# A change to a kernel

A Trainium2 kernel in Tile. Each change is traced through the code before it is run; then its result is given, and at the end why.

## The inputs

From the reference program:

~~~python
D_MODEL = 1024
BATCH = 1
SEQ = 256
DEPTH = 1
CTX_LEN = 256
GRID_W = 64
H_A = 4
DK_A = 128
DV_A = 128
C_A = H_A * DV_A
SHORT_CONV = 5
CHUNK = 64
H_B = 8
N_B = 64
C_B = H_B * N_B
LORA_W = 64
LORA_A = 64
LORA_G = 128
A_COLS = 4 * C_A + 4 * H_A
B_COLS = 3 * C_B + 2 * LORA_W + 2 * LORA_A + LORA_G
IN_COLS = A_COLS + B_COLS + 2 * D_MODEL
N_GROUPS = 4
EXPERTS_PER_GROUP = 8
N_EXPERTS = N_GROUPS * EXPERTS_PER_GROUP
TOP_K = 2
D_EXPERT = 256
NORM_EPS = 1e-6
LNX_EPS = 1e-5 * N_B
kernel_name = 'hybrid_gdn_rwkv7_hmoe_dit_block'
~~~

The reference program's inputs, by name, type and shape:

~~~text
x: float32 [1, 256, 1024]
c: float32 [1, 1024]
ctx: float32 [1, 256, 1024]
c_ctx: float32 [1024]
ada_w: float32 [1, 1024, 6144]
ada_b: float32 [1, 6144]
norm_mix_g: float32 [1, 1024]
norm_ffn_g: float32 [1, 1024]
w_in: float32 [1, 1024, 6032]
gdn_conv: float32 [1, 5, 1536]
gdn_a_log: float32 [1, 2, 4]
gdn_dt_bias: float32 [1, 2, 4]
gdn_onorm_g: float32 [1, 128]
rwkv_mu: float32 [1, 1920]
rwkv_w0: float32 [1, 2, 512]
rwkv_w2: float32 [1, 2, 64, 512]
rwkv_a0: float32 [1, 2, 512]
rwkv_a2: float32 [1, 2, 64, 512]
rwkv_g2: float32 [1, 128, 512]
rwkv_k_k: float32 [1, 512]
rwkv_k_a: float32 [1, 512]
rwkv_r_k: float32 [1, 8, 64]
rwkv_lnx_g: float32 [1, 512]
rwkv_lnx_b: float32 [1, 512]
w_o_a: float32 [1, 512, 1024]
w_o_b: float32 [1, 512, 1024]
w_out: float32 [1, 1024, 1024]
router_grp: float32 [1, 1024, 4]
router_grp_b: float32 [1, 4]
router_exp: float32 [1, 1024, 32]
router_exp_b: float32 [1, 32]
moe_w_gate: float32 [1, 4, 8, 1024, 256]
moe_w_up: float32 [1, 4, 8, 1024, 256]
moe_w_down: float32 [1, 4, 8, 256, 1024]
final_norm_g: float32 [1024]
~~~

## The kernel

This version passes the check below. Parts that the changes do not touch are left out, as marked.

~~~python
import math
from contextlib import ExitStack
import numpy as np
import concourse.bass as bass
import concourse.tile as tile
from concourse import mybir
F32 = mybir.dt.float32
F32R = mybir.dt.float32r
AF = mybir.ActivationFunctionType
ALU = mybir.AluOpType
AX = mybir.AxisListType
PSUM = bass.MemoryType.PSUM
DRAM = bass.MemoryType.DRAM
P = 128
D = 1024
KD = 8
L = 256
W0 = 64
R0 = 4
C = 64
NH = 4
HB = 8
NE = 32
F = 256
CAP = 32
LIM = CAP
EC = math.exp(-0.5)
EPS = 1e-6
LNEPS = 1e-5 * 64
PAR = {}
_off = 0
for _n, _w in (("g1", 8), ("adab", 16), ("mu", 15), ("w0", 8), ("a0", 8), ("kk", 4), ("ka", 4), ("rk", 4),
               ("lg", 4), ("lb", 4), ("conv", 60), ("og", 1), ("alog", 1), ("dtb", 1), ("am", 1), ("bm", 1)):
    PAR[_n] = (_off, _w)
    _off += _w
NPAR = _off
CST = {}
# ... lines 38 to 44 stand in the diff
def constants():
    c = np.zeros((P, NCST), np.float32)
    def put(n, a):
        o, w = CST[n]
        a = np.asarray(a, np.float32)
        c[:a.shape[0], o:o + w] = a.reshape(a.shape[0], w)
    p = np.arange(P)
    put("ident", np.eye(P))
    put("bd", (p[:, None] // 64 == p[None] // 64))
    put("ones", np.ones((P, P)))
    j = p[:, None] % 64
    i = np.arange(64)[None]
    strict = (j < i) * 1.0
    incl = (j <= i) * 1.0
    put("mka", -strict)
    put("mks", strict)
    put("nms", np.where(j < i, 0.0, -1e30))
    put("nmi", np.where(j <= i, 0.0, -1e30))
    half = p // 64
    mr = np.zeros((P, 2, 2, 64))
    for d in range(2):
        mr[:, d] = (np.where(half == d, -1.0, 1.0)[:, None] * incl)[:, None]
    put("mkr", mr)
    put("rst", np.broadcast_to((np.arange(512) % 64 != 0) * 1.0, (P, 512)))
    sc = np.zeros((64, 8))
    dg = np.zeros((64, 8, 8))
    for d in range(2):
        for h in range(NH):
            sc[32 * d + h, h] = 1
            sc[32 * d + 4 + h, 4 + h] = 1
            dg[32 * d + h, d * NH + h, :] = 1
    put("selc", sc)
# ... lines 77 to 84 stand in the diff
    def __init__(self, ctx, tc, A, dbg=None):
        self.nw = NB["w"]
        self.ctx, self.tc, self.nc, self.A, self.dbg = ctx, tc, tc.nc, A, dbg or {}
    def mm(self, out, lhsT, rhs, start=True, stop=True):
        return self.nc.tensor.matmul(out, lhsT, rhs, start=start, stop=stop)
    def tr(self, out, in_):
        self.nc.tensor.transpose(out, in_, self.cst("ident"))
    def tt(self, out, a, b, op=ALU.mult, eng=None):
        (eng or self.nc.vector).tensor_tensor(out=out, in0=a, in1=b, op=op)
    def ts(self, out, a, s1, op0, s2=None, op1=None, eng=None):
        kw = {} if op1 is None else {"op1": op1}
        (eng or self.nc.vector).tensor_scalar(out=out, in0=a, scalar1=s1, scalar2=s2, op0=op0, **kw)
    def stt(self, out, a, s, b, op0, op1, eng=None):
        (eng or self.nc.vector).scalar_tensor_tensor(out=out, in0=a, scalar=s, in1=b, op0=op0, op1=op1)
    def act(self, out, in_, func=AF.Copy, **kw):
        return self.nc.scalar.activation(out=out, in_=in_, func=func, **kw)
    def copy(self, out, in_, which):
        return self.act(out, in_) if which % 2 else self.nc.vector.tensor_copy(out, in_)
    def move(self, out, in_, eng):
        if eng == "A":
            self.act(out, in_)
        else:
            (self.nc.vector if eng == "V" else self.nc.gpsimd).tensor_copy(out, in_)
# ... lines 108 to 110 left out
    def cst(self, n, rows=P):
        o, w = CST[n]
        return self.cs[0:rows, o:o + w]
    def par(self, n, i=0, rows=P):
        o, w = PAR[n]
        return self.pr[0:rows, o + i:o + i + 1]
    def parw(self, n, rows=P):
        o, w = PAR[n]
        return self.pr[0:rows, o:o + w]
    @staticmethod
    def t(pool, name, *dims, tag=None, bufs=1, w=None, rows=P, dt=F32):
        n = int(np.prod(dims))
        t = pool.tile([rows, w or n], dt, tag=tag or name, bufs=bufs, name=name)[:, 0:n]
        if len(dims) > 1:
            names = "abcdef"[:len(dims)]
            t = t.rearrange(f"p ({' '.join(names)}) -> p {' '.join(names)}", **dict(zip(names, dims)))
        return t
    def e(self, name, *dims, rows=P):
        return self.t(self.pe, name, *dims, tag="e", bufs=NB["e"], w=520, rows=rows)
    def rt(self, name, *dims):
        return self.t(self.prt, name, *dims, tag="rt", bufs=NB["rt"], w=520)
    def psum(self, tag, name="ps"):
        b, w = PSB[tag]
        return (self.ps2 if tag in ("sc", "ch") else self.ps).tile([P, w], F32, tag=tag, bufs=b, name=name)
    def alt(self, *tags, name="ps"):
        self.turn = getattr(self, "turn", 0) + 1
        return self.psum(tags[self.turn % len(tags)], name)
    def rsq(self, out, ps, n, eps_i=0):
        self.act(out, ps, AF.Ln, scale=1.0 / n, bias=self.eps[0:out.shape[0], eps_i:eps_i + 1])
        self.act(out, out, AF.Exp, scale=-0.5)
    def setup(self):
        nc, A, ctx, tc = self.nc, self.A, self.ctx, self.tc
        self.cp = ctx.enter_context(tc.tile_pool(name="const", bufs=1))
        self.dp = ctx.enter_context(tc.tile_pool(name="dscr", bufs=1, space=DRAM))
        self.psx, self.psy = ExitStack(), ExitStack()
        self.ps = self.psx.enter_context(tc.tile_pool(name="ps", bufs=1, space=PSUM))
        self.ps2 = self.psy.enter_context(tc.tile_pool(name="ps2", bufs=1, space=PSUM, side="right"))
        self.cs = self.cp.tile([P, NCST], F32, name="cs")
        self.pr = self.cp.tile([P, NPAR], F32, name="pr")
        nc.scalar.dma_start(self.pr, A["par"])
        nc.scalar.dma_start(self.cs, A["cst"])
        self.eps = self.cp.tile([P, 2], F32, name="eps")
        for i, v in enumerate((EPS, LNEPS)):
            nc.gpsimd.memset(self.eps[:, i:i + 1], v)
        self.mhalf = self.cp.tile([P, 1], F32, name="mhalf")
# ... lines 156 to 167 stand in the diff
        nc.scalar.dma_start(raw, self.A["cT"])
        self.sc = self.cp.tile([P, KD, 32], F32, name="silc")
        nc.gpsimd.memset(self.sc, 0.0)
        self.act(sg, raw, AF.Tanh, scale=0.5)
        self.ts(raw, raw, 0.5, ALU.mult)
        self.stt(self.sc[:, :, 0:2], sg, 1.0, raw, ALU.add, ALU.mult)
        self.mod = self.cp.tile([P, 2, 2, 8], F32, name="mod")
    def spread(self, out, row, x, rows=slice(0, 64)):
        for i in range(2):
            self.mm(out, self.idr[rows, row:row + 1].to_broadcast([rows.stop - rows.start, out.shape[0]]), x[i][rows],
                    start=i == 0, stop=i == 1)
    def both(self, out, sel, h):
        for i in range(2):
# ... lines 181 to 192 stand in the diff
        for r in range(2):
            self.tt(m[:, :, r], pv[:, :, r], par("adab", 2), ALU.add)
            self.stt(m[:, 1, r], m[:, 1, r], 1.0, par("g1", 1)[:, 0], ALU.add, ALU.mult)
    def ada_rest(self, i, tags):
        b, q = divmod(i, 4)
# ... lines 198 to 204 stand in the diff
            self.tt(self.arow[b], self.arow[b], ps, ALU.add)
    def ada_rows(self, b):
        if b == 0:
            self.ascr = self.dp.tile([8, 512], F32, name="adascr")
        br = self.e("abr", 512)
        self.nc.gpsimd.memset(br, 0.0)
        for g in range(4):
            c0 = 2 * D + b * 2048 + g * 512
            self.nc.sync.dma_start(br[32 * g:32 * g + 1, :], self.A["ada_b"][:, c0:c0 + 512])
        self.tt(br, br, self.arow[b], ALU.add)
        for g in range(4):
            self.nc.sync.dma_start(self.ascr[4 * b + g:4 * b + g + 1, :], br[32 * g:32 * g + 1, :])
        self.adascr = self.ascr.rearrange("r n -> (r n)").unsqueeze(0)
    def split(self, hi, lo, x, eng=None):
        self.act(hi, x)
        self.tt(lo, x, hi.bitcast(F32), ALU.subtract, eng=eng or self.nc.gpsimd)
    def make_u(self, raw, pool):
        nc, A = self.nc, self.A
        self.u = self.t(pool, "u", KD, 2, L, tag="c8")
        xr = [self.t(raw, f"xr{i}", KD, L) for i in range(2)]
        xv = A["xT"].rearrange("(k p) n -> p k n", p=P)
        pss = [self.psum("gc", name="ssq") for _ in range(2)]
        for k in range(0, KD, 2):
            for s in range(2):
                x = xr[s][:, k:k + 2, :]
                nc.scalar.dma_start(x, xv[:, k:k + 2, s * L:(s + 1) * L])
                sq = self.e("sq", 2, L)
                self.tt(sq, x, x, eng=nc.gpsimd if s else None)
                for i in range(2):
                    self.mm(pss[s][:, 0:L], self.cst("ones"), sq[:, i, :], start=(k + i == 0),
                            stop=(k + i == KD - 1))
        rs = self.e("rsu", 2, L)
        for s in range(2):
            self.act(rs[:, s, :], pss[s][:, 0:L], AF.Ln, scale=1.0 / D, bias=self.eps[:, 0:1])
        self.act(rs, rs, AF.Exp, scale=-0.5)
        for k in range(KD):
            if k % 4 == 0:
                self.ada_first(k // 4, raw)
            for s in range(2):
                x = xr[s][:, k, :]
                sh, sc = (self.mod[:, i, 1 - s, k:k + 1] for i in range(2))
                self.stt(x, x, sc, rs[:, s, :], ALU.mult, ALU.mult)
                self.act(self.u[:, k, s, :], x, AF.Identity, bias=sh)
    def prefetch(self, ins, name):
        self.lastld = ins.ins
        self.npre += NB["pf"][name]
# ... lines 251 to 253 left out
    def more(self, n, after=None):
# ... lines 255 to 261 left out
    def piece(self, n, i, q, c=0, m=None, cs=None):
        e = 4 * q + i
        src = self.A[n][e].rearrange("p k c -> p (k c)")
        if (n, e) not in self.ew:
            self.ew[n, e] = self.ep[n, e % NSLOT[n]].tile([P, src.shape[1]], F32, tag=f"{n}{e % NSLOT[n]}", name=n)
        w, s = self.ew[n, e], slice(512 * c, 512 * (c + m) if m else None)
        if cs:
            w, src, s = w.rearrange("p (k c) -> p k c", c=D)[:, :, cs], self.A[n][e][:, :, cs], slice(None)
        return self.nc.sync.dma_start(w[:, s], src[:, s]).ins
    def wraw(self):
        return self.t(self.pw, "w", 512, bufs=self.nw)
    def whalf(self, src, pre=None):
        x = self.wraw()
# ... lines 275 to 278 left out
    def proj(self, m, both, tags=("pj",)):
        src = self.A["w_in"][m].rearrange("p k c -> p (k c)")
        ps = self.first.pop(m, None)
        ws = [self.whalf(src[:, i * 512:(i + 1) * 512]) for i in range(0 if ps is None else 1, 2)]
        if ps is None:
            ps = self.alt(*tags, name="pj")
        for i in range(2 - len(ws), 2):
            self.proj_mm(ps, ws[i - 2 + len(ws)], both, range(4 * i, 4 * i + 4))
        return ps
    EARLY = ("pj", "gc", "gc")
    def proj_first(self, m, tag):
        ps = self.psum(tag, "pj")
        self.proj_mm(ps, self.whalf(self.A["w_in"][m].rearrange("p k c -> p (k c)")[:, 0:512]), True, range(4))
        self.first[m] = ps
    def proj_mm(self, ps, w, both, ks):
        o = ps if both else ps[:, L:512]
        for k in ks:
            u = self.u[:, k].rearrange("p s n -> p (s n)") if both else self.u[:, k, 1]
            self.mm(o, w[:, k % 4 * P:(k % 4 + 1) * P], u, start=k == 0, stop=k == KD - 1)
    def shift_cols(self, ps, i, outs):
# ... lines 299 to 302 left out
        tm, s = self.e("shtm", 2, L), self.e("shs", 2, L)
        s0 = 0 if outs[0] is not None else 1
        if s0 == 0:
            self.act(xp[:, 0, 1:257], ps[:, 0:L])
            self.ts(tm[:, 0, :], ps[:, 0:L], self.omu[:, i:i + 1], ALU.mult)
        lv = ps[:, L:512].rearrange("p (r c) -> p c r", r=R0)
        self.act(xp[:, 1, 1:257].rearrange("p (c r) -> p c r", r=R0), lv)
        self.ts(tm[:, 1, :].rearrange("p (c r) -> p c r", r=R0), lv, self.omu[:, i:i + 1], ALU.mult)
        self.tt(s[:, s0:, :], xp[:, s0:, 0:256], xp[:, s0:, 2:258], ALU.add, eng=nc.gpsimd)
        for seg in range(s0, 2):
            self.stt(outs[seg], s[:, seg, :], self.hmu[:, i:i + 1], tm[:, seg, :], ALU.mult, ALU.add)
    def rwkv_lo(self, pool):
# ... lines 315 to 329 left out
        self.w2, self.a2 = self.t(pool, "w2", 512), self.t(pool, "a2", 512)
        nc.sync.dma_start(self.w2, self.A["w2"])
        nc.sync.dma_start(self.a2, self.A["a2"])
# ... lines 333 to 336 left out
    def rwkv_cols(self, pool, n, p, B):
        m0, i = {"k": (20, 4), "v": (24, 8), "r": (16, 0)}[n]
        for seg in range(n == "r", 2):
            B[n, seg] = self.t(pool, f"B{n}{seg}", 2, L, bufs=NB["kvr"])
# ... lines 341 to 344 left out
    def rwkv_v(self, seg, p, Bv, pool):
        vh = self.t(pool, "vh", 4, 2, 2, C, bufs=NB["vh"])
        for slot, d in ((0, 1), (1, 0)):
            self.act(vh[:, :, :, slot, :], self.dv(Bv, d).rearrange("p j (c n) -> p c j n", n=C))
        self.rput(seg, vh.rearrange("p c j a n -> p c (j a n)"), 1024 + 256 * p)
    def rwkv_g(self):
        g = self.cp.tile([P, L], F32, name="bg")
        self.shift_cols(self.proj(30, False, self.EARLY), 14, (None, g))
        self.act(g, g, AF.Tanh, scale=0.5)
# ... lines 354 to 366 left out
    def rwkv_prep(self, seg, p, B, ab, pool):
        nc = self.nc
        ch = lambda x: x.rearrange("p j (c n) -> p c j n", n=C)
# ... lines 370 to 372 left out
        kk, sq = self.rt("kk", 2, L), self.rt("kksq", 2, L)
        self.tt(kk, Bk, self.parw("kk")[:, 2 * p:2 * p + 2].unsqueeze(2).to_broadcast([P, 2, L]), eng=nc.gpsimd)
        self.tt(sq, kk, kk, eng=nc.gpsimd)
        ps = self.alt("pp", "ch", "ch", name="kkn")
        self.mm(ps, self.cst("bd"), f(sq))
        self.rsq(f(sq), ps, 1.0)
        self.tt(kk, kk, sq)
        kh = sq
        self.act(kh, kk, scale=0.5)
        kds, bks, acs = [], [], []
        for d in range(2):
            lw, ic = self.rt("lw", 2, L), self.rt("ic", 2, L)
            for wi, (wt, src, dst) in enumerate(((self.w2, self.Bw, lw), (self.a2, self.Ba, ic))):
                ps = self.alt("pp", "ch", "ch", name="lo")
                for jj in range(2):
# ... lines 388 to 391 left out
                    self.act(o, ps[:, jj * L:(jj + 1) * L], AF.Tanh, scale=0.5,
                             bias=self.hwa[:, wi * 8 + d * 4 + j:wi * 8 + d * 4 + j + 1])
            self.ts(f(lw), f(lw), 0.5, ALU.mult, 0.5, ALU.add)
            cum, ep = self.rt("cum", 2, L), self.rt("ep", 2, 4, C + 1)
            nc.vector.tensor_tensor_scan(out=f(cum), data0=self.cst("rst"), data1=f(lw), initial=0.0,
                                         op0=ALU.mult, op1=ALU.add)
            nc.gpsimd.memset(ep[:, :, :, 0:1], 1.0)
            self.act(ep[:, :, :, 1:C + 1], cum.rearrange("p j (c n) -> p j c n", n=C), AF.Exp, scale=-EC)
            em = ch(cum)
            self.act(f(cum), f(cum), AF.Exp, scale=EC)
# ... lines 402 to 409 left out
            bk = self.t(pool, "bk", 4, 2, 2, C, bufs=NB["bk"])
            self.tt(bk[:, :, :, 1 - d, :], ch(kd), em)
            self.tt(bk[:, :, :, d, :], ch(ic), em)
            self.rput(seg, x4(bk), 512 * d + 256 * p)
            n = 2 if seg else 1
            a = self.t(pool, "ar", 4, 2, n, C, bufs=NB["ar"], w=1024)
            self.tt(a[:, :, :, 0, :], ch(self.dv(kk, d)), ep[:, :, :, 0:C], eng=nc.gpsimd)
            if seg:
                self.tt(a[:, :, :, 1, :], ch(self.dv(B["r", 1], d)), ep[:, :, :, 1:C + 1], eng=nc.gpsimd)
            self.rput(seg, x4(a), 1536 + n * (256 * d + 128 * p))
            kds.append(kd), bks.append(bk), acs.append(a)
        if seg:
            b = kds[0]
            self.tt(b, b, kds[1][:, :, ::-1], ALU.add, eng=nc.gpsimd)
            self.tt(b, b, B["r", 1], eng=nc.gpsimd)
            self.tt(b, b, self.parw("rk")[:, 2 * p:2 * p + 2].unsqueeze(2).to_broadcast([P, 2, L]), eng=nc.gpsimd)
            ps = self.alt("pp", "ch", "ch", name="bps")
            self.mm(ps, self.cst("bd"), f(b))
            self.tt(b, ps.rearrange("p (j n) -> p j n", j=2), B["v", 1])
            nc.sync.dma_start(self.bonscr[:, 2 * p:2 * p + 2, :], b)
        abv = ab.rearrange("p (s j e) n -> p e s j n", s=4, j=4, e=2)
        m = self.cst("mka").unsqueeze(1).to_broadcast([P, 8, C])
        ps = self.psum("sc", name="abps")
        pv = ps.rearrange("p (e s j n) -> p e s j n", e=2, s=4, j=2)
        for e in range(2):
            r = slice(64 * e, 64 * e + 64)
            for s in range(4):
                for j in range(2):
                    for d in range(2):
                        self.mm(pv[64 * d:64 * d + 64, e, s, j, :], bks[d][r, s, j, d, :], acs[d][r, s, j, 0, :])
        for e in range(2):
            for s in range(4):
# ... lines 442 to 480 stand in the diff
            pv = ps.rearrange("p (u c) -> p u c", c=32)
            for u in range(16):
                for d in range(2):
                    r1, r2 = slice(64 * d, 64 * d + 32), slice(64 * d + 32, 64 * d + 64)
                    self.mm(pv[r2, u, :], ab[r1, 16 * q + u, 32:64], t1[r1, 16 * q + u, :])
            for d in range(2):
                r2 = slice(64 * d + 32, 64 * d + 64)
                self.copy(z[r2, us, :], pv[r2], d)
        for q in range(2):
            us = slice(16 * q, 16 * q + 16)
            ps = self.psum(tag, name="zps")[:, 0:512]
            pv = ps.rearrange("p (u c) -> p u c", c=32)
            for u in range(16):
                for d in range(2):
                    r1, r2 = slice(64 * d, 64 * d + 32), slice(64 * d + 32, 64 * d + 64)
                    self.mm(pv[r1, u, :], z[r2, 16 * q + u, :], T[r2, 16 * q + u, 32:64])
            for d in range(2):
                r1 = slice(64 * d, 64 * d + 32)
                self.copy(T[r1, us, 32:64], pv[r1], d)
    def rwkv_step(self, seg, s, T):
        nc = self.nc
        x = lambda name, *dims, bufs=2: self.t(self.prt, name, *dims, bufs=bufs)
        X, A = self.t(self.prx, "rX", 1536, bufs=NB["rX"]), self.t(self.prx, "rA", 512 + 512 * seg, w=1024, bufs=2)
        nc.sync.dma_start(X, self.rscr[seg][s, :, 0:1536])
        nc.sync.dma_start(A, self.rscr[seg][s, :, 1536:])
        BK = X[:, 0:1024].rearrange("p (d j a n) -> p d j a n", d=2, j=4, a=2)
        V = X[:, 1024:1536].rearrange("p (j a n) -> p j a n", j=4, a=2)
        AR = A.rearrange("p (d j a n) -> p d j a n", d=2, j=4, n=C)
        upd = seg == 0 or s < 3
        S, Sb = self.RS, self.RSb
        pc = self.PC[seg][:, :, :, s:s + 1]
        tm, uv = x("rtm", 2, 512), x("ruv", 2, 512)
        if upd:
            KE = self.t(self.prx, "rKE", 2, 4, P, bufs=1)
            self.tt(KE, X[:, 0:1024].rearrange("p (d j n) -> p d j n", d=2, j=4), pc.to_broadcast([P, 2, 4, P]),
                    eng=nc.gpsimd)
            ps = self.psum("sc", name="tmps")
# ... lines 518 to 520 left out
            for d in range(2):
                self.act(tm[:, d, :], ps[:, d * 512:d * 512 + 512], scale=self.cst("sgn")[:, d:d + 1])
            if S is not None:
                Sp = self.t(self.pst, "rS", 2, 4, C, bufs=1)
                for e in range(2):
                    r = slice(64 * e, 64 * e + 64)
                    self.tt(Sp[r], Sb[r, :, :, 64 * e:64 * e + 64], pc[r].to_broadcast([64, 2, 4, C]), eng=nc.gpsimd)
        ps = self.psum("ch", name="vps")
        for j in range(4):
            self.tr(ps[:, j * P:(j + 1) * P], V[:, j].rearrange("p a n -> p (a n)"))
        nc.vector.tensor_copy(uv[64:128, 0, :], ps[64:128, :])
        nc.vector.tensor_copy(uv[0:64, 1, :], ps[0:64, :])
        ak, rbk = x("rak", 2, 4, C), None
        if seg:
            rbk = [self.t(self.prx, "rbk", 2, 2, 2, C, bufs=NB["rbk"]) for _ in range(2)]
        for p in range(2):
            ps = self.psum("sc", name="akps")
            pv = ps.rearrange("p (e x) -> p e x", e=2)
            for e in range(2):
                r = slice(64 * e, 64 * e + 64)
                for j in range(2):
                    for d in range(2):
                        ko, uo = 64 * (1 - d), 64 * d
                        bk, a = BK[r, d, 2 * p + j], AR[r, d, 2 * p + j]
                        self.mm(pv[ko:ko + 64, e, j * C:(j + 1) * C], bk[:, 1 - d, :], a[:, 0, :])
                        if seg:
                            c0 = 128 + (2 * d + j) * C
                            self.mm(pv[ko:ko + 64, e, c0:c0 + C], bk[:, 1 - d, :], a[:, 1, :])
                            self.mm(pv[uo:uo + 64, e, c0:c0 + C], bk[:, d, :], a[:, 1, :])
            for e in range(2):
                self.tt(ak[:, e, 2 * p:2 * p + 2, :], pv[:, e, 0:128].rearrange("p (j n) -> p j n", n=C),
                        self.cst("mks").unsqueeze(1).to_broadcast([P, 2, C]))
            if seg:
                self.tt(rbk[p].rearrange("p e d j n -> p e (d j n)"), pv[:, :, 128:384],
                        self.cst("mkr").unsqueeze(1).to_broadcast([P, 2, 256]))
        rp = self.psum("ch", name="rps")
        rv = rp.rearrange("p (h n) -> p h n", n=C)
        for h in range(8):
            e, j = h % 2, h // 2
            for d in range(2):
                ur, kr = slice(64 * d, 64 * d + 64), slice(64 * (1 - d), 64 * (1 - d) + 64)
# ... lines 562 to 570 left out
        up = self.psum("ch", name="ups")
        uw = up.rearrange("p (h n) -> p h n", n=C)
        for h in range(8):
            for d in range(2):
                ur = slice(64 * d, 64 * d + 64)
                self.mm(uw[ur, h, :], T[ur, s * 8 + h, :], r1[ur, h, :])
        nc.vector.tensor_copy(uv[0:64, 0, :], up[0:64, :])
        self.act(uv[64:128, 1, :], up[64:128, :])
        if upd:
            sp = self.psum("ch", name="sps")
            sv = sp.rearrange("p (d j n) -> p d j n", d=2, j=4)
            if S is not None:
                self.mm(sp, self.cst("ident"), Sp.rearrange("p d j n -> p (d j n)"), start=True, stop=False)
            for h in range(8):
                r = slice(64 * (h % 2), 64 * (h % 2) + 64)
                for d in range(2):
                    self.mm(sv[r, d, h // 2, :], tm[:, d, h * C:(h + 1) * C], uv[:, d, h * C:(h + 1) * C],
                            start=S is None, stop=S is None or h > 5 and d == 1)
            self.RS = self.RSb = self.sbd[s % 2]
            for e in range(2):
                r = slice(64 * e, 64 * e + 64)
                self.copy(self.RSb[r, :, :, 64 * e:64 * e + 64], sv[r], e)
        if seg:
# ... lines 594 to 602 left out
            for d in range(2):
                c0 = s * C if d == 0 else L - (s + 1) * C
# ... lines 605 to 610 left out
    def rwkv_post(self, pool):
        nc, A = self.nc, self.A
        g2 = self.t(pool, "g2", 512)
# ... lines 614 to 617 left out
        yc, sq = self.t(pool, "yc", 4, L), self.t(pool, "ysq", 4, L)
# ... lines 619 to 631 left out
        ps = self.psum("sc", name="gate")
# ... lines 633 to 638 left out
    def gdn_ab(self):
        ps = self.proj(47, True, self.EARLY)
        ab = self.e("abx", 512, rows=64)
# ... lines 642 to 645 left out
    def gdn_conv(self, t, both):
        nc = self.nc
        ps = self.proj(t, both, self.EARLY)
# ... lines 649 to 652 left out
        pv = ps.rearrange("p (s n) -> p s n", s=2)
# ... lines 654 to 665 left out
        ch = lambda x: x.rearrange("p s (c n) -> p s c n", n=C)
# ... lines 667 to 677 left out
    def gdn_cols(self, q):
# ... lines 679 to 683 left out
        for h in range(NH):
# ... lines 685 to 687 left out
            sq = self.e("gsq", ns, 4, C)
# ... lines 689 to 699 left out
        for h in range(NH):
            ps = self.psum("gc", name="rnb")
            self.spread(ps[:, w], r.start + h, rp, r)
            pv = ps[:, w].rearrange("p (s c n) -> p s c n", s=ns, n=C)
# ... lines 704 to 731 left out
    def gdn_rows(self, keep):
        nc = self.nc
        ab = self.abx
        r = lambda n: self.e("g" + n, 512, rows=64)
        x, m, e, u = r("x"), r("m"), r("e"), r("u")
        G = self.t(keep, "gG", 512, rows=64)
# ... lines 738 to 752 left out
        self.act(x, ab, AF.Tanh, scale=0.5)
# ... lines 754 to 758 left out
    def gdn_gate(self, keep, dif):
        nc = self.nc
        G = self.G
        gs = G.rearrange("p (s n) -> p s n", n=C)
        ps = self.alt("gc", name="gcol")
# ... lines 764 to 796 left out
        ps = self.alt("gc", name="gsd")
# ... lines 798 to 801 left out
        pv = ps[:, 0:64].rearrange("p (d h s) -> p d s h", d=2, h=NH)
# ... lines 803 to 813 left out
    def gdn_kk(self, ML):
        for s in range(0, 8, 2):
            ps = self.psum("gc", name="kkp")
            pv = ps.rearrange("p (q h n) -> p q h n", q=2, n=C)
# ... lines 818 to 826 left out
    def gdn_kq(self):
        for s in range(0, 4, 2):
            ps = self.psum("gc", name="kqp")
            pv = ps.rearrange("p (q h n) -> p q h n", q=2, n=C)
# ... lines 831 to 837 left out
    def gdn_step(self, s, T, tmp):
        nc = self.nc
        lat = s >= 4
        S = self.GS
# ... lines 842 to 849 left out
        ps = self.psum("pp", name="gkt")
# ... lines 851 to 854 left out
        ps = self.psum("pp", name="gvt")
# ... lines 856 to 868 left out
        ps = self.psum("gc", name="gup")
# ... lines 870 to 889 left out
        if lat:
            for d in range(2):
                r = slice(64 * d, 64 * d + 64)
                ps = self.psum("gc", name="gop")
                pv = ps[:, 0:256].rearrange("p (h n) -> p h n", h=NH)
# ... lines 895 to 897 left out
                c0 = (s - 4) * C if d == 0 else L - (s - 3) * C
# ... lines 899 to 904 left out
    def gdn_post(self, z, sq, y, c, tag):
# ... lines 906 to 908 left out
        ps = self.psum(tag, name="gon")[:, 0:512]
        pv = ps.rearrange("p (h c n) -> p h c n", h=NH, n=C)
# ... lines 911 to 932 left out
    def out_cols(self, j, i, y, tags, pre=None):
        gt = self.t(self.pe, "gt", L, tag="e1", bufs=NB["e1"])
# ... lines 935 to 940 left out
    def merge_b(self, y, tbs):
        rv = lambda x: x.rearrange("p (r c) -> p r c", r=R0)
        for j in range(KD):
            gt, o = self.out_cols(j, 1, y, ("pj", "ch", "ch"))
# ... lines 945 to 947 left out
    def merge_a(self, y, tbs, m, tmp):
        for j in range(KD):
            gt, o = self.out_cols(j, 0, y, ("pj", "gc", "gc"), "ma")
# ... lines 951 to 965 left out
    def rows(self, gf):
        nc, A = self.nc, self.A
# ... lines 968 to 977 left out
    def bias(self, pool):
        sh, ps = self.t(pool, "sh", P, rows=8), self.alt("pj", "gc", "gc", name="shp")
        self.nc.sync.dma_start(sh, self.adascr[0, D:2 * D].rearrange("(k n) -> k n", k=KD))
        self.nc.tensor.transpose(ps[:, 0:8], sh, self.cst("ident", 8)[:, 0:8])
        sc = self.t(pool, "shc", 8)
        self.nc.vector.tensor_copy(sc, ps[:, 0:8])
        ps = self.alt("pj", "gc", "gc", name="shp")
# ... lines 985 to 987 left out
    def residual(self, x, n, pool):
        nc, rows, cs = self.nc, self.mrow, self.half[n]
# ... lines 990 to 1008 left out
        ps = self.psum("mx", name="lg")
# ... lines 1010 to 1042 left out
    def first_max(self, v, m, sel, tmp, rm):
        sh = list(v.shape)
        wide = lambda x: x.unsqueeze(2).to_broadcast(sh)
# ... lines 1046 to 1049 left out
    def route(self, pool, hold):
# ... lines 1051 to 1057 left out
        gm, ge, gs, gsel, t4, rm = s("gm"), s("ge", 4), s("gs"), s("gsel", 4), s("t4", 4), s("rm")
# ... lines 1059 to 1066 left out
        m1, m2, e1, e2, t8, w1, w2 = s("m1"), s("m2"), s("e1", 8), s("e2", 8), s("t8", 8), s("w1"), s("w2")
# ... lines 1068 to 1087 left out
        ps = self.psum("mx", name="rk")
# ... lines 1089 to 1109 left out
    def moe_quad(self, pool, hold, q, acc):
# ... lines 1111 to 1127 left out
        for t in range(2):
            o = pool.tile([P, 4, CAP], F32, tag="oh", bufs=4, name="oh")
            self.tt(o, self.cst("iota")[:, 0:CAP].unsqueeze(1).to_broadcast([P, 4, CAP]),
                    self.slot[:, t, es].unsqueeze(2).to_broadcast([P, 4, CAP]), ALU.is_equal)
            ow = pool.tile([P, 4, CAP], F32, tag="ohw", bufs=2, name="ohw")
            self.tt(ow, o, self.cw[:, t, es].unsqueeze(2).to_broadcast([P, 4, CAP]))
# ... lines 1134 to 1137 left out
        for hf in range(2):
            ps = self.psum("mx", name="xsp")
            for i in range(4):
                k = hf * 4 + i
# ... lines 1142 to 1144 left out
            self.copy(xs[hf], ps.rearrange("p (k n) -> p k n", k=4), hf)
        ps = self.psum("mx", name="gup")
        for k in range(KD):
            for i in range(4):
                self.mm(ps[32 * i:32 * i + 32, :], xs[k // 4][:, k % 4, 32 * i:32 * i + 32], wgu[i][:, k, :],
                        start=(k == 0), stop=(k == KD - 1))
# ... lines 1151 to 1164 left out
        for n in range(2):
            cs = slice(n * 512, (n + 1) * 512)
            self.tt(y[n], pss[n], self.g2[:, cs])
            for t in range(2):
                self.mm(acc[t][n], ohT[:, t * P:(t + 1) * P], y[n], start=False, stop=(q == 7))
    def overflow(self, pool):
        nc, tc, A = self.nc, self.tc, self.A
# ... lines 1172 to 1174 left out
        hT = pool.tile([P, KD, L], F32, name="ohT")
# ... lines 1176 to 1182 left out
        mo = [self.t(pool, f"mo{t}", D) for t in range(2)]
        for m in mo:
            nc.gpsimd.memset(m, 0.0)
        with tc.For_i(0, NE, 1) as e:
            a = pool.tile([P, KD, 512], F32, name="ova")
            nc.sync.dma_start(a, A["wgu"][bass.ds(e, 1)].rearrange("o p k f -> p (o k) f"))
            b = pool.tile([P, 2, D], F32, name="ovb")
            nc.sync.dma_start(b, A["wd"][bass.ds(e, 1)].rearrange("o p k f -> p (o k) f"))
# ... lines 1191 to 1193 left out
            for t in range(2):
                ps = self.psum("mx", name="ovg")
                for k in range(KD):
                    self.mm(ps, hT[:, k, t * P:(t + 1) * P], a[:, k, :], start=(k == 0), stop=(k == KD - 1))
# ... lines 1198 to 1211 left out
        for t in range(2):
            self.tt(mo[t], mo[t], self.g2)
            for n in range(2):
                cs = slice(n * 512, (n + 1) * 512)
# ... lines 1216 to 1219 left out
    def sums(self, n):
        if not hasattr(self, "rl"):
            self.rl = [[self.rpool.tile([P, 1], F32, tag=f"rl{t}{i}", name="rl") for i in range(2)] for t in range(2)]
        for t in range(2):
            self.act(self.over("gvc", "sqs", 512), self.acc[t][n], AF.Square, scale=D ** -0.5, accum_out=self.rl[t][n])
    def final(self, pool):
        nc = self.nc
        o = [self.t(pool, f"fo{t}", D) for t in range(2)]
        self.sums(1)
        for t in range(2):
            self.tt(o[t][:, self.half[0]], self.acc[t][0], self.gl[:, self.half[0]])
        for t in range(2):
            ro = self.rl[t][0]
            self.ts(ro, ro, self.rl[t][1], ALU.add, EPS, ALU.add)
            self.tt(ro, ro, self.mhalf, ALU.pow, eng=nc.gpsimd)
            for n, cs in enumerate(self.half):
                if n:
                    self.stt(o[t][:, cs], self.acc[t][n], ro, self.gl[:, cs], ALU.mult, ALU.mult)
                else:
                    self.act(o[t][:, cs], o[t][:, cs], scale=ro)
                (nc.sync if n else nc.scalar).dma_start(self.A["out"][t * P:(t + 1) * P, cs], o[t][:, cs])
NSLOT = {"wgu": 6, "wd": 7}
EPA = (("wgu", 0),)
# ... lines 1243 to 1249 stand in the diff
    def colp(v, n):
        return np.ascontiguousarray(v.reshape(n, P).T)
    pr = np.zeros((P, NPAR), np.float32)
    def put(n, a):
        off, w = PAR[n]
        pr[:a.shape[0], off:off + w] = a
    put("g1", colp(g["norm_mix_g"][0], 8))
    put("adab", colp(g["ada_b"][0, :2048], 16))
    put("mu", colp(g["rwkv_mu"][0], 15))
    put("w0", colp(g["rwkv_w0"][0], 8))
    put("a0", colp(g["rwkv_a0"][0], 8))
    put("kk", colp(g["rwkv_k_k"][0], 4))
    put("ka", colp(g["rwkv_k_a"][0], 4))
    put("rk", colp(g["rwkv_r_k"][0], 4))
    put("lg", colp(g["rwkv_lnx_g"][0], 4))
    put("lb", colp(g["rwkv_lnx_b"][0], 4))
    put("conv", np.ascontiguousarray(g["gdn_conv"][0].reshape(5, 12, P).transpose(2, 1, 0).reshape(P, 60)))
    put("og", colp(g["gdn_onorm_g"][0], 1))
    v = np.zeros((64, 4), np.float32)
    for d in range(2):
# ... lines 1270 to 1273 left out
    for i, n in enumerate(("alog", "dtb", "am", "bm")):
        put(n, v[:, i:i + 1])
    o["par"] = pr
    o["cst"] = constants()
    o["cT"] = np.ascontiguousarray(np.stack([g["c"][0], g["c_ctx"]], 0).reshape(2, KD, P).transpose(2, 1, 0))
    o["ada_w"] = g["ada_w"][0]
    o["ada_b"] = g["ada_b"]
    o["xT"] = np.ascontiguousarray(np.concatenate([g["ctx"][0], g["x"][0]], 0).T)
    o["x"] = g["x"][0]
    w = g["w_in"][0]
    cols = np.concatenate([np.arange(0, 2048), np.arange(2064, 6032)])
    wm = w[:, cols[:2048 + 1920]]
    wm = np.concatenate([wm, w[:, 3984:]], 1)
    wab = np.zeros((D, P), np.float32)
# ... lines 1288 to 1290 left out
    wm = np.concatenate([wm, wab], 1)
    o["w_in"] = np.ascontiguousarray(wm.reshape(KD, P, 48, P).transpose(2, 1, 0, 3))
    wo = np.concatenate([g["w_o_a"][0], g["w_o_b"][0]], 0)
    o["w_o"] = np.ascontiguousarray(wo.reshape(KD, P, KD, P).transpose(2, 1, 0, 3))
    o["w2"] = g["rwkv_w2"][0].reshape(P, 512)
    o["a2"] = g["rwkv_a2"][0].reshape(P, 512)
    o["g2"] = g["rwkv_g2"][0]
    o["w_out"] = g["w_out"][0]
    o["rt"] = np.ascontiguousarray(np.concatenate([g["router_grp"][0], g["router_exp"][0]], 1)
                                   .reshape(KD, P, 36).transpose(1, 0, 2))
    o["rb"] = np.concatenate([g["router_grp_b"][0], g["router_exp_b"][0]])[None]
    wg = g["moe_w_gate"][0].reshape(NE, KD, P, F)
    wu = g["moe_w_up"][0].reshape(NE, KD, P, F)
    o["wgu"] = np.ascontiguousarray(np.concatenate([wg, wu], 3).transpose(0, 2, 1, 3))
    o["wd"] = np.ascontiguousarray(g["moe_w_down"][0].reshape(NE, 2, P, D).transpose(0, 2, 1, 3))
    o["gf"] = g["norm_ffn_g"]
    o["gl"] = g["final_norm_g"][None]
    return {k: np.ascontiguousarray(v) for k, v in o.items()}
def build(tc, A, dbg=None, upto="all"):
    def pool(st, name, side="left"):
        return st.enter_context(tc.tile_pool(name=name, bufs=1, side=side, reuse_waits="tile"))
    def hi(n):
        return tc.high_priority(NB["hi"][n]) if n in NB["hi"] else ExitStack()
    with ExitStack() as ctx:
        k = K(ctx, tc, A, dbg)
        k.setup()
        k.rpool = ctx.enter_context(tc.tile_pool(name="rpool", bufs=1))
        base = ExitStack()
        wst = ExitStack()
        k.pw = pool(wst, "w")
        k.pc8, k.pe = (pool(base, n) for n in ("c8", "e"))
        with ExitStack() as mix:
            k.RS = k.RSb = k.GS = None
            k.rwkv_scr()
            pab = pool(mix, "ab")
            chs, rch = ExitStack(), ExitStack()
            with ExitStack() as ph1:
                k.silu_c()
# ... lines 1329 to 1335 stand in the diff
                    k.prt = pool(s, "rt")
                    rg = pool(s, "rgrp")
                    k.first = {}
                    for m, tag in NB["fp"]:
                        k.proj_first(m, tag)
                    k.rwkv_lo(lo)
                    B = [{}, {}]
                    for p in range(2):
                        k.rwkv_cols(kvr, "k", p, B[p])
                        with hi(f"p0{p}"):
                            k.rwkv_prep(0, p, B[p], ab[0], rg)
                    with hi("i0"):
                        t0 = k.inverse(ab[0], pinv, T0, 0)
                    for p in range(2):
                        for n in NB["vr"]:
                            k.rwkv_cols(kvr, n, p, B[p])
                        for seg in range(2):
                            k.rwkv_v(seg, p, B[p]["v", seg], rg)
                        if p < NB["pe"]:
                            with hi(f"p1{p}"):
                                k.rwkv_prep(1, p, B[p], ab[1], rg)
                    for p in range(NB["pe"], 2):
                        with hi(f"p1{p}"):
                            k.rwkv_prep(1, p, B[p], ab[1], rg)
                    with hi("j0"):
                        k.inverse_join(ab[0], pinv, T0, t0, "sc")
                    if NB["zf"]:
                        k.gdn_z()
                        k.gate_cols(range(0, NB["g0"]), ("pj",))
                gp = pool(chs, "gdn")
                k.gdn_scr()
                k.gdn_ab()
                with hi("rw"):
                    k.gdn_rows(gp)
# ... lines 1370 to 1376 left out
                n = {"G": NB["g0"], "R": 0, "r": 0}
# ... lines 1378 to 1380 left out
                def gate():
                    k.gdn_gate(gp, k.t(pab, "gdif", 8, NH, C, tag="ab0"))
                def inv1():
                    t[1] = k.t(mp, "iT", 32, C)
                    x = k.inverse(ab[1], pinv, t[1], 1)
                    k.inverse_join(ab[1], pinv, t[1], x, "sc")
# ... lines 1387 to 1389 left out
                def inv2():
                    t[2] = k.t(pinv, "TG", 32, C, tag="iT")
                    t[3] = k.inverse(t["m"], pinv, t[2], 2)
                def filler():
                    i = nxt("G")
                    k.gate_cols(range(i, i + 1), NB["gt"])
# ... lines 1396 to 1401 left out
                parts = {"K": lambda: k.gdn_cols(0), "Q": lambda: k.gdn_cols(1), "V": k.gdn_v, "G": filler,
                         "R": lambda: k.rwkv_step(0, nxt("R"), T0), "r": latent,
                         "g": gate, "i": inv1, "k": keys, "I": inv2, "q": k.gdn_kq,
                         "J": lambda: k.inverse_join(t["m"], pinv, t[2], t[3], NB["jt"])}
                for x in NB["go"]:
                    with hi(x):
                        parts[x]()
                TG, gm = t[2], n["G"]
            rch.close()
            if not NB["zf"]:
                k.gdn_z()
            k.rwkv_g()
            k.gate_cols(range(gm, max(gm, NB["g1"])), NB["gu"])
# ... lines 1415 to 1417 left out
            with hi("g0"):
                for i in range(NB["gi"]):
                    k.gdn_step(i, TG, gx)
            pw = k.pw
            if NB["w2"]:
                k.pw = pool(chs, "w2")
                k.nw = NB["w2"]
            k.gate_cols(range(max(gm, NB["g1"]), 16), ("pj", "ch", "ch"))
            tbs = k.t(pab, "tbs", KD, L, tag="ab1")
            with ExitStack() as s:
                po = pool(s, "post")
                with hi("po"):
                    y = k.rwkv_post(po)
                with hi("mb"):
                    k.merge_b(y, tbs)
            with hi("gs"):
                for i in range(NB["gi"], 8):
                    k.gdn_step(i, TG, gx)
            chs.close()
# ... lines 1437 to 1442 left out
            for i, ws in enumerate(EP0):
                ep.update(dict.fromkeys(ws, pool(ctx, f"ep{i}", "right")))
            k.wr, k.br = k.t(hold, "wr", KD, 36), k.t(hold, "br", 36)
            k.nc.scalar.dma_start(k.wr, A["rt"])
# ... lines 1447 to 1457 left out
            sq = k.RY
# ... lines 1459 to 1475 left out
        with ExitStack() as me:
# ... lines 1477 to 1497 left out
            with tc.tile_pool(name="mp", bufs=1) as mp:
# ... lines 1499 to 1501 left out
        with tc.If(n > 0):
            with tc.tile_pool(name="ov", bufs=1) as ovp:
                k.overflow(ovp)
                k.sums(0)
        with tc.tile_pool(name="fp", bufs=1) as fp:
            k.final(fp)
_OUTS = [((256, 1024), "float32")]
def kernel(**inputs):
# ... lines 1510 to 1513 left out
    arrays, A = {}, {}
    for name, a in layout(inputs).items():
        arrays[f"in_{name}_dram"] = a
        A[name] = nc.dram_tensor(f"in_{name}_dram", a.shape, F32, kind="ExternalInput").ap()
    A["out"] = nc.dram_tensor("out_0_dram", (L, D), F32, kind="ExternalOutput").ap()
# ... lines 1519 to 1522 left out
~~~

## The check

Each version is built for the chip and then run in the instruction-level simulator with its race detector on. The run must end, and the outputs must be finite and agree with the reference within bounds. A version can fail by a data race, a semaphore race, a deadlock, NaN or inf, wrong values, a read of memory that it has not written, or a refusal by the build. The simulator fills memory that was never written with NaN and refuses most reads of bytes that still belong to an earlier tile. Tile gives a tile its slot at its first write; tiles of one tag take their slots in the order in which the code first writes them, while other ready work may be reordered; a deadlock over slots is found when the kernel is built. The race detector takes semaphore waits and drains, with what follows from them, as order. Queue order serves between TensorE's matmuls and transposes, except in the row-tile case below; on another engine it does not order a compute instruction's write after an earlier compute instruction's read, whatever the distance. It also counts as data races, when nothing orders them, two engines on one PSUM bank and 32-partition quadrant, reads included; two matmuls from different row tiles of one tiling mode into one bank and quadrant; and two Pool instructions in which different Q7 cores both read or both write the same 16 partitions, the cores being counted from each operand's start partition. A wait on an engine's compute instruction covers its earlier compute instructions. Most reads of SBUF or PSUM bytes last written under another tensor's name are refused, padding included.

## Change 1, to the kernel above

~~~diff
--- before.py
+++ after.py
@@ -38,7 +38,7 @@
 _off = 0
 for _n, _w in (("ident", 128), ("bd", 128), ("ones", 128), ("mka", 64), ("mks", 64), ("mkr", 256), ("nms", 64),
                ("nmi", 64), ("rst", 512), ("selc", 8), ("dgd", 64), ("sgn", 2), ("lt", 128), ("iota", 32),
-               ("hot", 35)):
+               ("fold", 64), ("hot", 35), ("low", 1)):
     CST[_n] = (_off, _w)
     _off += _w
 NCST = _off
@@ -77,8 +77,10 @@
     put("dgd", dg)
     put("sgn", np.stack([np.where(half == 0, -1, 1), np.where(half == 0, 1, -1)], 1))
     put("lt", (p[:, None] < p[None]))
+    put("fold", p[:, None] % 64 == np.arange(64)[None])
     put("iota", np.broadcast_to(np.arange(32), (P, 32)))
     put("hot", np.broadcast_to(np.arange(35) == 3, (P, 35)))
+    put("low", (p % 32 >= 16) * 1.0)
     return c
 PSB = {"pp": (1, 512), "sc": (1, 1024), "pj": (1, 512), "gc": (2, 512), "ch": (2, 512), "mx": (4, 512)}
 class K:
@@ -156,12 +158,9 @@
         nc.gpsimd.memset(self.mhalf, -0.5)
         self.idr = self.cp.tile([P, P], F32R, name="idr")
         self.act(self.idr, self.cst("ident"))
-    def ada_mm(self, ps, cols, ks, tile):
-        for k in ks:
-            for g, c0 in enumerate(cols):
-                w = tile()
-                self.nc.sync.dma_start(w, self.A["ada_w"][k * P:(k + 1) * P, c0:c0 + 512])
-                self.mm(ps[32 * g:32 * g + 32, :], self.sc[:, k, :], w, start=(k == ks[0]), stop=(k == ks[-1]))
+    def ada_mm(self, ps, w, k, groups, start, stop):
+        for i, g in enumerate(groups):
+            self.mm(ps[32 * g:32 * g + 32, :], self.sc[:, k, :], w[:, i * 512:(i + 1) * 512], start=start, stop=stop)
     def silu_c(self):
         nc = self.nc
         raw, sg = self.e("craw", KD, 2), self.e("csg", KD, 2)
@@ -181,12 +180,16 @@
             self.mm(out, sel[:, h].rearrange("p d n -> p (d n)"), self.Gp[i][0:64], start=i == 0, stop=i == 1)
     def ada_first(self, hf, pool):
         ps = self.psum(NB["at"][0], name="ada0")[:, 0:512]
-        self.ada_mm(ps, [v * D + hf * 512 for v in range(2)], range(KD), lambda: self.t(pool, "aw", 512, bufs=12))
-        a = self.e("a0", 512, rows=64)
-        self.nc.vector.tensor_copy(a, ps[0:64, :])
+        for k in range(KD):
+            w = self.t(pool, "aw", 1024, bufs=6)
+            self.nc.sync.dma_start(w.rearrange("p (v c) -> p v c", v=2),
+                                   self.A["ada_w"][k * P:(k + 1) * P, 0:2 * D].rearrange("p (v c) -> p v c", v=2)[:, :, hf * 512:hf * 512 + 512])
+            self.ada_mm(ps, w, k, (2 * (k % 2), 2 * (k % 2) + 1), k < 2, k > 5)
+        a = self.e("a0", 512)
+        self.nc.vector.tensor_copy(a, ps)
         pt = self.psum(NB["at"][1], name="adat")
         for j in range(4):
-            self.nc.tensor.transpose(pt[:, j * 64:(j + 1) * 64], a[:, j * P:(j + 1) * P], self.cst("ident", 64)[:, 0:64])
+            self.mm(pt[:, j * 64:(j + 1) * 64], a[:, j * P:(j + 1) * P], self.cst("fold"))
         pv = pt[:, 0:256].rearrange("p (j v r) -> p v r j", j=4, v=2)[:, :, 0:2]
         m = self.mod[:, :, :, 4 * hf:4 * hf + 4]
         par = lambda n, v: self.parw(n).rearrange("p (v k) -> p v k", v=v)[:, :, 4 * hf:4 * hf + 4]
@@ -198,7 +201,10 @@
         if i == 0:
             self.arow = [self.e(f"arow{j}", 512) for j in range(2)]
         ps = self.alt(*tags, name="ada")
-        self.ada_mm(ps, [2 * D + b * 2048 + g * 512 for g in range(4)], (2 * q, 2 * q + 1), self.wraw)
+        for k in (2 * q, 2 * q + 1):
+            w = self.t(self.pwa, "wa", 2048, bufs=NB["wa"])
+            self.nc.sync.dma_start(w, self.A["ada_w"][k * P:(k + 1) * P, 2 * D + b * 2048:2 * D + (b + 1) * 2048])
+            self.ada_mm(ps, w, k, range(4), k % 2 == 0, k % 2 == 1)
         if q == 0:
             self.copy(self.arow[b], ps, NB["aa"])
         else:
@@ -442,39 +448,54 @@
                 self.tt(abv[:, e, s, 2 * p:2 * p + 2], pv[:, e, s], m[:, 0:2])
     def inverse(self, ab, pool, T, which):
         nc = self.nc
-        kc = NB["ip"][which]
         rows = [slice(32 * b, 32 * b + 32) for b in range(4)]
-        sq = lambda n: self.t(pool, n, 32, 32, bufs=NB["imt"])
-        mt, xt, tm = sq("imt"), sq("ixt"), self.t(pool, "itm", 288)
+        wide = lambda n: self.t(pool, n, 32 * 32 + 32, bufs=NB["imt"])
+        sq = lambda x: x[:, 0:1024].rearrange("p (c i) -> p c i", i=32)
+        both = lambda x: x.rearrange("p (b r) -> p b r", b=2)[:, :, 0:512].rearrange("p b (c i) -> p b c i", i=32)[:, :, :, 0:16]
+        mtw, xtw, tm = wide("imt"), wide("ixt"), self.t(pool, "itm", 128)
+        mt, xt, md, xd = sq(mtw), sq(xtw), both(mtw), both(xtw)
         by_i = lambda x: x.rearrange("p c i -> p i c")
-        xf = xt.rearrange("p c i -> p (c i)")
-        nc.gpsimd.memset(xf, 0.0)
-        nc.gpsimd.memset(xf[:, 0:1024:33], 1.0)
+        nc.gpsimd.memset(xtw, 0.0)
+        nc.gpsimd.memset(xtw[:, 0:1024:33], 1.0)
         for b in (1, 3):
             self.move(ab[rows[b], :, 0:32], ab[rows[b], :, 32:64], NB["im"][2 * (b // 2)])
         nc.vector.transpose(out=by_i(mt), in_=by_i(ab[:, :, 0:32]))
-        tp = self.t(pool, "itp", 31 * max(kc, 1))
-        for j in range(31):
-            n = 31 - j
-            for lo, hi, eng, buf in ((0, min(kc, j + 1), nc.gpsimd, tp), (kc, j + 1, nc.vector, tm)):
-                if hi <= lo:
-                    continue
-                b = [P, hi - lo, n]
-                t = buf[:, 0:(hi - lo) * n].rearrange("p (c i) -> p c i", i=n)
-                o = xt[:, lo:hi, j + 1:]
-                self.tt(t, xt[:, lo:hi, j:j + 1].to_broadcast(b), mt[:, j, j + 1:].unsqueeze(1).to_broadcast(b), eng=eng)
-                self.tt(o, o, t, ALU.add, eng=eng)
+        for j in range(15):
+            n = 15 - j
+            b = [P, 2, j + 1, n]
+            t = tm[:, 0:2 * (j + 1) * n].rearrange("p (b c i) -> p b c i", b=2, i=n)
+            o = xd[:, :, 0:j + 1, j + 1:]
+            self.tt(t, xd[:, :, 0:j + 1, j:j + 1].to_broadcast(b), md[:, :, j:j + 1, j + 1:].to_broadcast(b))
+            self.tt(o, o, t, ALU.add)
         nc.vector.transpose(out=by_i(T[:, :, 0:32]), in_=by_i(xt))
-        for b in (1, 3):
-            self.move(T[rows[b], :, 32:64], T[rows[b], :, 0:32], NB["im"][1 + 2 * (b // 2)])
-            nc.gpsimd.memset(T[rows[b], :, 0:32], 0.0)
-        t1 = sq("imt")
+        t1 = sq(wide("imt"))
         nc.vector.transpose(out=by_i(t1), in_=xt)
         return t1
     def inverse_join(self, ab, pool, T, t1, tag):
         nc = self.nc
         rows = [slice(32 * b, 32 * b + 32) for b in range(4)]
-        z = self.t(pool, "ixt", 32, 32, bufs=NB["imt"])
+        z = self.t(pool, "ixt", 32 * 32 + 32, bufs=NB["imt"])[:, 0:1024].rearrange("p (u c) -> p u c", c=32)
+        v16 = lambda ps: ps[:, 0:512].rearrange("p (u c) -> p u c", c=16)
+        nc.gpsimd.memset(z, 0.0)
+        pv = v16(self.psum(tag, name="zps"))
+        for u in range(32):
+            for r in rows:
+                self.mm(pv[r, u, :], ab[r, u, 0:32], t1[r, u, 0:16])
+        self.act(z[:, :, 0:16], pv, scale=self.cst("low"))
+        pv = v16(self.psum(tag, name="zps"))
+        for u in range(32):
+            for r in rows:
+                self.mm(pv[r, u, :], z[r, u, :], T[r, u, 16:32])
+        self.tt(T[:, :, 16:32], T[:, :, 16:32], pv, ALU.add)
+        pv = v16(self.psum(tag, name="zps"))
+        for u in range(32):
+            for r in rows[0::2]:
+                self.mm(pv[r, u, :], T[r, u, 0:32], z[r, u, 0:16])
+        for r in rows[0::2]:
+            self.tt(t1[r, :, 0:16], t1[r, :, 0:16], pv[r], ALU.add)
+        for b in (1, 3):
+            self.move(T[rows[b], :, 32:64], T[rows[b], :, 0:32], NB["im"][1 + 2 * (b // 2)])
+            nc.gpsimd.memset(T[rows[b], :, 0:32], 0.0)
         for q in range(2):
             us = slice(16 * q, 16 * q + 16)
             ps = self.psum(tag, name="zps")[:, 0:512]
@@ -1243,7 +1264,7 @@
 EP0 = ((("wgu", 1), ("wd", 0)), (("wgu", 2), ("wd", 1)))
 EP1 = (("wgu", 3), ("wgu", 4), ("wd", 2))
 PRE = (("wgu", 0), ("wgu", 1), ("wgu", 2), ("wd", 0), ("wgu", 3), ("wd", 1), ("wd", 2), ("wd", 3))
-NB = {'st': 2, 'ys': 'PP', 'yc': [1, 1], 'hn': 'VAVA', 'im': 'AAPP', 'e': 7, 'rt': 13, 'w': 10, 'e1': 4, 'o2': 2, 'kvr': 2, 'cv': 'PVVPPVPPPVVV', 'g1': 3, 'g2': 0, 'imt': 1, 'gi': 0, 'hi': {'gp': 2000, 'R': 2000, 'i': 2000, 'gs': 2000, 'I': 2000, 'J': 2000, 'p11': 200, 'j0': 1500, 'g': 400, 'V': -400, 'rw': 2000}, 'zf': 1, 'g0': 1, 'pe': 0, 'vr': 'vr', 'jt': 'pp', 'go': 'KGGgGGRRGRRikIVGQqJrrrrG', 'rX': 1, 'rbk': 2, 'ixt': 1, 'vh': 2, 'bk': 4, 'ar': 3, 'gm': 7, 'fp': [[28, 'pj'], [29, 'gc'], [20, 'gc'], [21, 'ch'], [22, 'ch']], 'at': ['pp', 'sc'], 'pf': {'ma': 2, 'oo': 0.5}, 'pm': 8, 'aa': 1, 'gr': 0, 'gu': ['pj', 'gc', 'gc'], 'gq': 2, 'gk': 2, 'w2': 12, 'ip': [0, 0, 4], 'gt': ['pj']}
+NB = {'st': 2, 'wa': 1, 'ys': 'PP', 'yc': [1, 1], 'hn': 'VAVA', 'im': 'AAPP', 'e': 7, 'rt': 13, 'w': 10, 'e1': 4, 'o2': 2, 'kvr': 2, 'cv': 'PVVPPVPPPVVV', 'g1': 3, 'g2': 0, 'imt': 1, 'gi': 0, 'hi': {'gp': 2000, 'R': 2000, 'i': 2000, 'gs': 2000, 'I': 2000, 'J': 2000, 'p11': 200, 'j0': 1500, 'g': 400, 'V': -400, 'rw': 2000}, 'zf': 1, 'g0': 1, 'pe': 0, 'vr': 'vr', 'jt': 'pp', 'go': 'KGGgGGRRGRRikIVGQqJrrrrG', 'rX': 1, 'rbk': 2, 'ixt': 1, 'vh': 2, 'bk': 4, 'ar': 3, 'gm': 7, 'fp': [[28, 'pj'], [29, 'gc'], [20, 'gc'], [21, 'ch'], [22, 'ch']], 'at': ['pp', 'sc'], 'pf': {'ma': 2, 'oo': 0.5}, 'pm': 8, 'aa': 1, 'gr': 0, 'gu': ['pj', 'gc', 'gc'], 'gq': 2, 'gk': 2, 'w2': 12, 'gt': ['pj']}
 def layout(inp):
     g = {k: np.asarray(v) for k, v in inp.items()}
     o = {}
@@ -1329,7 +1350,7 @@
                 with ExitStack() as s:
                     k.make_u(pool(s, "xr"), k.pc8)
                 ab = [k.t(pab, f"ab{i}", 32, C) for i in range(2)]
-                pinv = pool(chs, "inv")
+                k.pwa, pinv = pool(chs, "wa"), pool(chs, "inv")
                 T0 = k.t(pinv, "iT", 32, C)
                 with ExitStack() as s:
                     lo, kvr = pool(s, "lo"), pool(s, "kvr")
~~~

### Trace

1. The hunks in order.
- `CST`: adds `"fold"` (64 columns) and `"low"` (1 column); `cs` grows by 65 floats.
- `constants`: `fold[p, c] = (p % 64 == c)`, `low[p] = (p % 32 >= 16)`.
- `ada_mm`: takes a loaded `w` and writes `ps[32 * g:32 * g + 32, :]` per group.
- `ada_first`: tag `aw` becomes 1024 wide with 6 bufs; four partition groups in bank `pp`; transposes become matmuls against `fold` into `sc`.
- `ada_rest`: one 2048-wide load per `k`, tag `wa`, pool `pwa`.
- `inverse`: `imt` and `ixt` become 1056 wide, `itm` 128; the loop runs 15 trips on two 16-blocks; `itp` goes; the move and memset on `T` leave.
- `inverse_join`: `z` is 1056 wide; three new matmul stages into `psum(tag)` tiles; the move and memset on `T` arrive.
- `NB`: `'wa': 1` added, `'ip'` removed.
- `build`: pool `wa` opens on `chs` before `inv`.

2. `ada_first`, flags. Trip k=0 writes groups 0 and 1 with `start` true; k=1 writes groups 2 and 3 with `start` true; k=2 to 5 accumulate; k=6 and k=7 stop. Does the start at k=1 clear the bits of k=0? The Trainium skill, "PSUM — Partial Sum Buffer", states that a first matmul clears bits only in the quadrants it writes, here 32 partitions each, so groups 0 and 1 keep theirs. The operands `self.sc[:, k, :]` and `w` span all 128 partitions, so these are column tiles of one row tile. All 128 partitions of `ps` are written before `tensor_copy(a, ps)`.

3. `fold`. The product gives `pt[n, c] = a[c, n] + a[c + 64, n]`. Column 0 sums group 0 (even k, v=0) and group 2 (odd k, v=0); column 32 sums groups 1 and 3 (v=1). The view `"p (j v r) -> p v r j"` with r of 32 reads exactly those. Each of the four matmuls starts and stops alone on 64 disjoint columns, so cleared bits leave finished data in place. Rows 2 to 31 of each group come from `memset(self.sc, 0.0)` and are finite zeros.

4. `ada_rest`. For q=0, k=0 starts all four groups and k=1 stops them; `w[:, i * 512:(i + 1) * 512]` covers 2048 columns. With one buf, the load at k=1 waits for four matmuls of k=0, which need only `ps` and `sc`; no cycle arises among these lines. The callers of `ada_rest` are left out, so its place relative to the creation of `k.pwa` and to `chs.close()` cannot be checked.

5. Space. `wa` adds 8192 bytes per partition; `imt` and `ixt` add 128 each; `itm` drops 640 and `itp` drops up to 496; `cs` adds 260; `aw` stays at 6 × 4096 = 24576. The net is about 7.5 KiB. The total cannot be formed from the printed lines, so a refusal for space stays open.

6. `inverse`, indices. `both` splits 1056 into two rows of 528, and 528 = 16 × 32 + 16, so block 1 begins at element (c=16, i=16). Its last element is 528 + 15 × 32 + 15 = 1023, inside the 1024 that the transpose writes into `mt`; the 32 padding floats of `mtw` are never read. `xtw` is zeroed whole, then the diagonal set at stride 33 by the same partitions. `tm` needs 2(j+1)(15−j): 30 at j=0, 128 at j=7, 30 at j=14, which fits 128. The operands have three free dims, all in SBUF from partition 0, all on VectorE. `t1` takes the single `imt` slot after the last read of `md`, and only its first 1024 floats are written and read.

7. `inverse_join`, slots and first reads. `z` takes the single `ixt` slot once both transposes have read `xt`; `memset(z, 0.0)` writes all 1024 floats before stage 2 reads `z[r, u, :]`. `ab[r, u, 0:32]` on rows 1 and 3 was filled by the move in `inverse`. `T[:, :, 16:32]` was written by `transpose(out=by_i(T[:, :, 0:32]), ...)`. The move on rows 1 and 3 now follows the update of `T[:, :, 16:32]`, and the memset follows the move, both tracked as dependencies on `T`. Each `zps` tile has one slot and is released by its evacuation.

8. `inverse_join`, stage 1 on TensorE. The line is `self.mm(pv[r, u, :], ab[r, u, 0:32], t1[r, u, 0:16])`. `v16` takes `ps[:, 0:512]`, 2048 bytes, which is one bank for both `sc` and `pp`. For u=0 the four matmuls read SBUF partitions 0–31, 32–63, 64–95, 96–127 and write PSUM columns 0–15 on the same partitions. The Trainium skill, "TensorE: Matmul & The Clock Gate", states that the row tile comes from the operands' start partition and the column tile from the output's, so the tiles are (0,0), (32,32), (64,64), (96,96). These are four different row tiles in one bank. Do two of them share a quadrant? At u=0, u=16 (columns 256–271) and u=31 (columns 496–511), row tile 32b writes only quadrant b, since the output slice `pv[r, u, :]` uses the same `r` as both inputs. The check counts a race for different row tiles only in one bank and quadrant, and each quadrant here sees a single row tile, ordered by the queue.

9. Stages 2 and 3. Stage 2 again uses `r` for `pv`, `z` and `T`; stage 3 uses rows 0 and 2 only, and its evacuation reads only `pv[r]` for those rows, so no unwritten partition is read. Across stages, the next `zps` tile reuses the bank: the following old stage writes `pv[r2]` from row tile `r1`, a different row tile on quadrants 1 and 3 than stage 2 used. The slot is granted only after the evacuations, which waited on the matmuls' semaphores, so this is ordered. Each evacuation runs on one engine: ScalarE for stage 1, VectorE for stages 2 and 3, with one PSUM input each.

10. Values. Let N be the 32 × 32 strict upper block held in `ab` as [j, i], with off-diagonal block N12. The loop leaves the block-diagonal inverse D; `T` holds D as [c, i] and `t1` holds its transpose as [i, c]. Stage 1 gives out[i, c] = Σ_j N[j, i] D[c, j] for c < 16, which is nonzero only for j < 16. The `low` scale keeps i ≥ 16, so `z` holds (D1 N12) transposed. Stage 2 gives out[c, i'] = Σ_i z[i, c] D[i, i'] = D1 N12 D2 for c < 16 and zero for c ≥ 16; adding it completes `T`, with the plus sign of `o += t`. Stage 3 gives out[i', c] = Σ_i T[i, i'] z[i, c], where only rows i ≥ 16 count and these hold [0, D2]; this is the transposed correction for `t1`. The later code reads `t1[r1]` only, rows 0 and 2, which matches `rows[0::2]`.

11. Weighing. No printed line gives a certain fault. The riskiest new access is the set of four row tiles writing one bank in stages 1 and 2; it is closed by `pv[r, u, :]` sharing `r` with its inputs, which keeps one row tile per quadrant. Next come the 7.5 KiB of growth against an unknown total, and the unseen callers of `ada_rest` with a single `wa` slot. The forecast is a pass, with a build refusal as the main alternative.

Verdict before the run: it passes the check (chance of passing: 62 in 100).

### Result

The version passed the check. It also gave the right result on a Trainium2 chip.

## Why change 1 passed

A near version failed with a data race:

~~~text
PsumBankConflict: PSUM bank conflict (core 0): PE WRITE(adat_193) and the earlier PE WRITE(adat_193) both use PSUM bank 4, partitions 0-31, and nothing orders them: the earlier instruction is PE instruction #33 and engine PE is only synchronized with PE instructions through #32. PSUM collision: two Tensor Engine matmuls from different row tiles (stationary operands at SBUF partitions 0 and 64, tiling mode 64x128) write the same PSUM bank quadrant (partitions 0-127 and 0-127) without ordering. The PE array runs different row tiles of one tiling mode concurrently; on trn2 this is NRT error 1004 (PSUM_COLLISION) at 4 or more fp32 columns per matmul and silently wrong sums at 1-2 columns.
[cut]
~~~

From that version to this one:

~~~diff
--- before.py
+++ after.py
@@ -39,5 +39,5 @@
 for _n, _w in (("ident", 128), ("bd", 128), ("ones", 128), ("mka", 64), ("mks", 64), ("mkr", 256), ("nms", 64),
                ("nmi", 64), ("rst", 512), ("selc", 8), ("dgd", 64), ("sgn", 2), ("lt", 128), ("iota", 32),
-               ("hot", 35), ("low", 1)):
+               ("fold", 64), ("hot", 35), ("low", 1)):
     CST[_n] = (_off, _w)
     _off += _w
@@ -78,4 +78,5 @@
     put("sgn", np.stack([np.where(half == 0, -1, 1), np.where(half == 0, 1, -1)], 1))
     put("lt", (p[:, None] < p[None]))
+    put("fold", p[:, None] % 64 == np.arange(64)[None])
     put("iota", np.broadcast_to(np.arange(32), (P, 32)))
     put("hot", np.broadcast_to(np.arange(35) == 3, (P, 35)))
@@ -189,7 +190,5 @@
         pt = self.psum(NB["at"][1], name="adat")
         for j in range(4):
-            for i in range(2):
-                r = slice(64 * i, 64 * i + 64)
-                self.mm(pt[:, j * 64:(j + 1) * 64], a[r, j * P:(j + 1) * P], self.cst("ident")[r, r], start=i == 0, stop=i == 1)
+            self.mm(pt[:, j * 64:(j + 1) * 64], a[:, j * P:(j + 1) * P], self.cst("fold"))
         pv = pt[:, 0:256].rearrange("p (j v r) -> p v r j", j=4, v=2)[:, :, 0:2]
         m = self.mod[:, :, :, 4 * hf:4 * hf + 4]
~~~

The riskiest place was the sum of the partition groups in `ada_first`, where partitions c and c + 64 of `a` must be added.

The near version did this with two matmuls per j, using `a[r, j * P:(j + 1) * P]` with `r = slice(64 * i, 64 * i + 64)`. Their stationary operands start at SBUF partitions 0 and 64, and both write all 128 partitions of `pt[:, j * 64:(j + 1) * 64]`. The message names that pair: two writes of `adat_193`, tiling mode 64x128, bank 4, unordered.

The message states the rule: different row tiles of one tiling mode run concurrently, so queue order does not protect a shared bank quadrant. The Trainium skill, "PSUM — Partial Sum Buffer", reports error 1004 for this at 4 or more columns. These matmuls have 64 columns; no chip run of the near version is shown.

The line `self.mm(pt[:, j * 64:(j + 1) * 64], a[:, j * P:(j + 1) * P], self.cst("fold"))` contracts all 128 partitions in one row tile, and `fold` does the addition.

`inverse_join` puts four row tiles in one bank, but `pv[r, u, :]` shares `r` with its inputs, giving one row tile per quadrant. That page quotes the vendor as forbidding a shared bank outright, while its measurement and the message count by quadrant. The chip run was right.

The trace in hindsight. The forecast was right. Step 8 holds, with one row tile per quadrant in `inverse_join`, but it is not where the near version differs. Step 3 checked the values and flags of the `fold` matmul but never its row tile, which is the hazard the near version hit. Step 11 therefore ranked another access as riskiest.

One step is false. Step 3 names columns 0 and 32 and says the view "reads exactly those". The slice `[:, :, 0:2]` keeps r = 0 and 1, so it reads columns 0, 1, 32 and 33 of each 64.

Step 4 rested on the left-out callers of `ada_rest`, and step 5 could not form the space total. The result settles both: the 7572 added bytes fit, and one `wa` slot gives no deadlock.

To carry over. When a change adds matmuls whose operands start at different SBUF partitions, list the row tile and the PSUM bank and quadrant of each one. Two row tiles of one tiling mode on one quadrant are not ordered by the queue, even inside one accumulation group.
